# Hybrid decoder: retention, latent attention, delta rule, block attention and routed experts

A Trainium2 kernel in raw Bass, and a series of changes to it. Each change is traced through the code, then its result is given.

The sync engine streams weight units into a 12-slot ring, and the tensor engine multiplies them against activations held in SBUF. Products of `narrow` rotate through PSUM banks 0 to 3, counted by `tile_done` when written and by one `evacuated` semaphore per bank when stored. Banks 4 to 7 serve attention scores, transposes, norm sums, the delta-rule products and the expert sums. The scalar engine does activations and stores, the vector engine does elementwise work and residual adds, and GpSimd builds the attention bias with DMAs. All ordering across engines, and most of it within the vector engine, comes from hand-placed semaphore counts, with tile numbers that the tensor, scalar and vector programs each keep for themselves.

## The inputs

The reference program's inputs, by name, type and shape:

~~~text
x: float32 [1, 256, 1024]
meta: float32 [16, 1024]
norm_mix_g: float32 [2, 1024]
norm_ffn_g: float32 [2, 1024]
ret_w_in: float32 [1, 1024, 6144]
ret_gn_g: float32 [1, 2048]
ret_w_o: float32 [1, 2048, 1024]
mla_norm_kv_g: float32 [1024]
mla_w_kv_a: float32 [1024, 576]
mla_kv_a_norm_g: float32 [512]
mla_w_kv_b: float32 [512, 2048]
mla_w_q_a: float32 [1, 1024, 768]
mla_q_a_norm_g: float32 [1, 768]
mla_w_q_b: float32 [1, 768, 1536]
mla_w_o: float32 [1, 1024, 1024]
ffn_w1: float32 [2, 1024, 2816]
ffn_w3: float32 [2, 1024, 2816]
ffn_w2: float32 [2, 2816, 1024]
final_g: float32 [1024]
c_2: float32 [1, 1024]
rel_bias_2: float32 [32, 8]
final_norm_w_2: float32 [1024]
norm1_w_2: float32 [1, 1024]
norm2_w_2: float32 [1, 1024]
w_mod_2: float32 [1, 1024, 6144]
b_mod_2: float32 [1, 6144]
w_in_2: float32 [1, 1024, 5640]
conv_w_2: float32 [1, 4, 1536]
a_log_2: float32 [1, 4]
dt_bias_2: float32 [1, 4]
onorm_w_2: float32 [1, 128]
w_up_a_2: float32 [1, 512, 1024]
w_up_b_2: float32 [1, 512, 1024]
w_out_2: float32 [1, 1024, 1024]
w_rg_2: float32 [1, 1024, 4]
b_rg_2: float32 [1, 4]
w_re_2: float32 [1, 1024, 32]
b_re_2: float32 [1, 32]
w_e_gate_2: float32 [1, 4, 8, 1024, 256]
w_e_up_2: float32 [1, 4, 8, 1024, 256]
w_e_down_2: float32 [1, 4, 8, 256, 1024]
~~~

## The kernel

This version passes the check below. Parts that the changes do not touch are left out, as marked.

~~~python
from contextlib import ExitStack
import numpy as np
import concourse.bass as bass
from concourse import mybir
F32 = mybir.dt.float32
ALU = mybir.AluOpType
ACT = mybir.ActivationFunctionType
AX = mybir.AxisListType.X
P = 128
D = 1024
DT = D // P
META, SEQ = 16, 256
T0 = META + SEQ
TOK = [(0, META), (META, META + P), (META + P, T0)]
PAD = P - META
CHUNK = 64
RMS_EPS, GN_EPS = 1e-6, 1e-5
NEG = -1e30
RH, RDK, RDV = 4, 256, 512
MH, NOPE, ROPE = 8, 128, 64
QR, KVR = 768, 512
QT, KVT = QR // P, KVR // P
FF = 2816
FT = FF // P
AH, AHD = 8, 64
BH, BHD = 4, 128
CONV = 4
NG, EPG, EF = 4, 8, 256
NE = NG * EPG
BUCKETS = 32
MODS = 6
UB = 8
UNIT = UB * P
SLOTS = 12
BANKS = 4
VEC = {}
# ... lines 37 to 43 left out
NVEC = _at
TAB = {}
_at = 0
SC_W = T0 + SEQ + P
MLA_W = (META + P) + T0
MOBA_W = P + SEQ
# ... lines 50 to 54 left out
NTAB = _at
UNITS = (MODS * D * D + D * (2 * RH * RDK + 2 * RH * RDV) + RH * RDV * D + D * (KVR + P) + D * QR + KVR * MH * 256
         + QR * MH * (NOPE + ROPE) + D * D + 2 * 3 * D * FF
         + D * (3 * 512 + 3 * 512 + 512 + 2 * D) + 2 * 512 * D + D * D + NE * 3 * D * EF) // (P * UNIT)
def constants():
    f = np.float32
    tab = np.zeros((P, NTAB), f)
    def put(name, a, rows=P):
        tab[:rows, TAB[name]:TAB[name] + a.shape[1]] = a
# ... lines 64 to 100 left out
    put("iota", np.broadcast_to(np.tile(np.arange(8), 2), (P, 16)))
# ... lines 102 to 142 left out
def vectors(i):
# ... lines 144 to 147 left out
    w36 = np.concatenate([i["w_rg_2"][0], i["w_re_2"][0]], axis=1)
    b36 = np.concatenate([i["b_rg_2"][0], i["b_re_2"][0]])
    parts = [cols(i["c_2"]), cols(i["b_mod_2"][0]), cols(i["norm_mix_g"][0]), cols(i["norm_ffn_g"][0]),
             cols(i["ret_gn_g"][0]), cols(i["mla_norm_kv_g"]), cols(i["norm_mix_g"][1]), cols(i["mla_kv_a_norm_g"]),
             cols(i["mla_q_a_norm_g"][0]), cols(i["norm_ffn_g"][1]), cols(i["final_g"]), cols(i["norm1_w_2"][0]),
             cols(i["norm2_w_2"][0]), cols(i["final_norm_w_2"]), cols(i["onorm_w_2"][0]), conv,
             rep(np.tile(i["a_log_2"][0], 2)), rep(np.tile(i["dt_bias_2"][0], 2)), rep(np.tile(b36, 2)),
             rows(i["w_in_2"][0][:, 3584:3592]), rows(w36)]
    return np.concatenate(parts, axis=1)
def build(nc, weights, vectors_in, tables_in, tokens_in, rel_bias, skew, out):
    with ExitStack() as ctx:
        def sb(name, *shape):
            return ctx.enter_context(nc.sbuf_tensor(name, list(shape), F32))
        def sem(name):
            return ctx.enter_context(nc.semaphore(name))
        ring = sb("ring", P, SLOTS, UNIT)
        vec = sb("vec", P, NVEC)
        tab = sb("tab", P, NTAB)
        h = sb("h", P, DT, T0)
# ... lines 167 to 219 left out
        NP = 2 * BH
        LT = carve(NP, P)
        X = carve(NP, P)
        Y = carve(NP, P)
        TM = carve(NP, P)
        PT = carve(NP, P)
        decT = carve(NP, P)
        ML = carve(NP, P)
        def problems(a):
            return a.rearrange("p a (t b) -> p (a t) b", t=2)
# ... lines 230 to 266 left out
        SM = dict(c=0, g=16, beta=24, b=40, a=48, sp=56, ea=64, G=72, R=80, H=88, eG=104, eR=112, eH=120, abs=136, bg=144)
        G_COL = [(p % 2) * BH + p // 2 for p in range(2 * BH)]
        def M(name, k=0, n=1):
            return small[:, SM[name] + k:SM[name] + k + n]
        bank = [ctx.enter_context(nc.psum_tensor(f"bank{n}", [P, 512], F32)) for n in range(8)]
        def V(name, k=0, n=1):
            return vec[:, VEC[name] + k:VEC[name] + k + n]
        def C(name, k=0, n=P, rows=P):
            return tab[0:rows, TAB[name] + k:TAB[name] + k + n]
# ... lines 276 to 285 left out
        def S(name):
            if name not in made:
                made[name] = sem(name)
            return made[name]
        def done(n):
            return n + 1
        def freed(n):
            return n // BANKS + 1
        def wait_stored(eng, n):
            eng.wait_ge(evacuated[n % BANKS], freed(n))
# ... lines 296 to 321 left out
        XC = slice(META, T0)
        ALL = slice(0, T0)
        block = ctx.enter_context(nc.Block())
        @block.sync
        def _(sp):
            def load(slot, unit):
                sp.dma_start(ring[:, slot, :], unit).then_inc(slot_loaded[slot], 16)
            for s in range(SLOTS):
                load(s, weights[s])
            rounds = UNITS // SLOTS
            with sp.Fori(1, rounds) as r:
                for s in range(SLOTS):
                    sp.wait_ge(unit_begun, (r - 1) * SLOTS + s + 2)
                    load(s, weights[bass.ds(r * SLOTS + s, 1)].rearrange("a p n -> (a p) n"))
            for u in range(rounds * SLOTS, UNITS):
                sp.wait_ge(unit_begun, u - SLOTS + 2)
                load(u % SLOTS, weights[u])
            for k in range(DT):
                sp.wait_ge(normed, norm_out["final2"] + k + 1)
                sp.dma_start(out[:, k, :], hn[:, k, 0:SEQ]).then_inc(S("out_stored"), 16)
            sp.wait_ge(S("out_stored"), 16 * DT)
        @block.gpsimd
        def _(pool):
            nc.gpsimd.memset(relb[:, :], NEG).then_inc(S("rel_zeroed"), 1)
            pool.wait_ge(S("rel_zeroed"), 1)
            pool.dma_start(relb[0:BUCKETS, :], rel_bias).then_inc(rel_loaded, 16)
            pool.wait_ge(S("bias_row"), AH)
            pool.dma_start(skew.rearrange("a p x -> p a x"), bias_w).then_inc(S("skew_written"), 16)
            pool.wait_ge(S("skew_written"), 16)
            pool.wait_ge(S("ret_out"), 4 * RH)
            flat = P * 512
            for a in range(AH):
                for off, lo, n in ((255, 0, P), (127, P, SEQ)):
                    pool.dma_start(bias_a[:, a, lo:lo + n],
                                   bass.AP(skew.tensor, a * flat + off, [[511, P], [1, n]])).then_inc(S("bias_loaded"), 16)
            pool.wait_ge(S("bias_loaded"), 16 * 2 * AH)
        @block.tensor
        def _(pe):
            mm = nc.tensor.matmul
            pos = [0, 0]
            def weight(k_offset=0, turn=None, per_turn=0):
                blk = pos[0]
                pos[0] += 1
                unit, place = divmod(blk, UB)
                slot = unit % SLOTS
                if place == 0:
                    want = 16 * (unit // SLOTS + 1)
                    pe.wait_ge(slot_loaded[slot], want if turn is None else turn * (16 * per_turn) + want)
                return ring[:, slot, place * P:(place + 1) * P], place == 0
            def narrow(K, moving, cols, ready=None, turn=None, tiles_per_turn=0, rounds_per_turn=0):
                t = pos[1]
                pos[1] += 1
                dst = bank[t % BANKS]
                if t >= BANKS:
                    want = freed(t - BANKS)
                    pe.wait_ge(evacuated[t % BANKS],
                               want if turn is None else turn * (tiles_per_turn // BANKS) + want)
                for k in range(K):
                    if ready:
                        ready(k)
                    w, first = weight(turn=turn, per_turn=rounds_per_turn)
                    last = mm(dst[:, 0:cols], w, moving(k), start=k == 0, stop=k == K - 1)
                    if first:
                        last.then_inc(unit_begun, 1)
                last.then_inc(tile_done, 1)
# ... lines 387 to 407 left out
            def norm_sum(name, K, cols):
                for k in range(K):
                    pe.wait_ge(squared, norm_sq[name] + k + 1)
                    last = mm(bank[7][:, 0:cols], ones, sq[:, k, 0:cols], start=k == 0, stop=k == K - 1)
                last.then_inc(summed, 1)
            def normed_ready(name, extra=0):
                return lambda k: pe.wait_ge(normed, norm_out[name] + extra + k + 1)
# ... lines 415 to 426 left out
            mm(bank[0][:, 64:65], ones, small[:, 0:1], start=True, stop=True,
               skip_group_check=True).then_inc(tile_done, 1)
            pe.wait_ge(rel_loaded, 16)
            for a in range(AH):
# ... lines 431 to 486 left out
            def feed_forward(layer, src, cols):
                name = f"ffn{layer}"
                norm_sum(name, DT, cols)
                ready = normed_ready(name)
                for k in range(DT):
                    ready(k)
                turns = 2 * FT // SLOTS
                start = list(pos)
                with pe.Fori(0, turns) as r:
                    for t in range(SLOTS):
                        narrow(DT, lambda k: src(hn, k), cols, turn=r, tiles_per_turn=SLOTS, rounds_per_turn=1)
                pos[0] = start[0] + turns * SLOTS * UB
                pos[1] = start[1] + turns * SLOTS
                for t in range(turns * SLOTS, 2 * FT):
                    narrow(DT, lambda k: src(hn, k), cols)
                for t in range(DT):
                    narrow(FT, lambda k: ff_act[:, k, 0:cols], cols,
                           (lambda k: wait_stored(pe, at[name] + 2 * k + 1)) if t == 0 else None)
            feed_forward(0, lambda a, k: a[:, k, :], T0)
            norm_sum("mix1", DT, T0)
            for t in range(KVT + 1):
                narrow(DT, lambda k: kvn[:, k, :], T0, normed_ready("mix1") if t == 0 else None)
            for t in range(QT):
                narrow(DT, lambda k: hn[:, k, XC], SEQ, normed_ready("mix1", DT) if t == 0 else None)
            norm_sum("ckv", KVT, T0)
            norm_sum("cq", QT, SEQ)
            for t in range(MH):
                narrow(KVT, lambda k: ckv[:, k, :], T0, normed_ready("ckv") if t == 0 else None)
            for g in range(2):
                wide(KVT, lambda k: ckv[:, k, :], TOK)
            for t in range(MH + 4):
                narrow(QT, lambda k: cq[:, k, :], SEQ, normed_ready("cq") if t == 0 else None)
            def attention(tag, heads, score, put):
                for i in range(heads + 1):
                    if i < heads:
                        score(i, bank[4 + i % 2]).then_inc(S(tag + "_scored"), 1)
                    if i >= 1:
                        j = i - 1
                        pe.wait_ge(S(tag + "_p"), i)
                        if j:
                            pe.wait_ge(S(tag + "_pt"), j)
                        put(j)
            def mla_score(i, dst):
# ... lines 530 to 540 left out
                return last
            def values(tag, j, pv, v_cols, meta, rows):
                key0 = META if meta else 0
                second = key0 + P
                nc.tensor.transpose(bank[6][:, 0:P], pv[:, key0:key0 + P], ident)
                nc.tensor.transpose(bank[6][:, P:2 * P], pv[:, second + key0:second + key0 + P], ident)
                last = nc.tensor.transpose(bank[6][:, 2 * P:3 * P], pv[:, second + key0 + P:second + key0 + 2 * P], ident)
                last.then_inc(S(tag + "_turned"), 1)
                if meta:
                    if j:
                        pe.wait_ge(S(tag + "_ptm"), j)
                    nc.tensor.transpose(bank[7][0:META, 0:P], pv[:, 0:META], ident)
                    nc.tensor.transpose(bank[7][0:META, P:2 * P], pv[:, second:second + META],
                                        ident).then_inc(S(tag + "_turnedm"), 1)
                t = pos[1]
                pos[1] += 1
                wait_stored(pe, t - BANKS)
                dst = bank[t % BANKS]
                pe.wait_ge(S(tag + "_pt"), j + 1)
                pt = pt_m if meta else pt_a
                v = v_m if meta else v_a
                o = 1 if meta else 0
                mm(dst[rows, 0:SEQ], v[:, o, v_cols], pt[:, 0, 0:SEQ], start=True, stop=False, skip_group_check=True)
                last = mm(dst[rows, P:SEQ], v[:, o + 1, v_cols], pt[:, 0, SEQ:3 * P], start=False, stop=not meta,
                          skip_group_check=True)
                if meta:
                    pe.wait_ge(S(tag + "_ptm"), j + 1)
                    last = mm(dst[rows, 0:SEQ], v[0:META, 0, v_cols], pt_meta[0:META, 0, :], start=False, stop=True,
                              skip_group_check=True)
                last.then_inc(tile_done, 1)
            def mla_values(j):
                if j == 0:
                    wait_stored(pe, at["vm"] + 5)
                values("mla", j, p_m[:, j % 2, :], slice(j * P, (j + 1) * P), True, slice(0, P))
            attention("mla", MH, mla_score, mla_values)
            for t in range(DT):
                narrow(MH, lambda k: o_m[:, k, :], SEQ,
                       (lambda k: wait_stored(pe, at["am"] + k)) if t == 0 else None)
            feed_forward(1, lambda a, k: a[:, k, XC], SEQ)
            norm_sum("final", DT, SEQ)
            norm_sum("n1", DT, SEQ)
            hb = lambda k: hn[:, k, 0:SEQ]
            for k in range(DT):
                pe.wait_ge(S("hb_ready"), k + 1)
            for tt in range(2):
                for k in range(DT):
                    last = mm(bank[4][:, 8 * tt:8 * tt + 8], hn[:, k, tt * P:(tt + 1) * P], V("wba", 8 * k, 8),
                              start=k == 0, stop=k == DT - 1)
            last.then_inc(S("ba_done"), 1)
            for t in range(12):
# ... lines 591 to 597 left out
            for p in range(NP):
                last = mm(bank[6 + p // 4][:, (p % 4) * P:(p % 4 + 1) * P],
                          M("g", G_COL[p]).to_broadcast([P, P]), C("upto"), start=True, stop=True)
            last.then_inc(S("row_g"), 1)
            for p in range(NP):
                last = mm(bank[4 + p // 4][:, (p % 4) * P:(p % 4 + 1) * P],
# ... lines 604 to 609 left out
            pe.wait_ge(S("beta_rows"), 1)
            pe.wait_ge(S("exp_rows"), 1)
            for j in range(4):
                last = mm(bank[4 + j][:, :], ones, l2sq[:, j * 512:(j + 1) * 512], start=True, stop=True)
# ... lines 614 to 641 left out
            for lv in range(6):
                pe.wait_ge(S("ml_ready"), lv + 1)
                for half in range(2):
                    if lv and half == 0:
                        pe.wait_ge(S("inv_ready"), lv)
                    for p in range(4 * half, 4 * half + 4):
                        last = mm(bank[4 + half][:, (p % 4) * P:(p % 4 + 1) * P], ML[:, p, :],
# ... lines 649 to 665 left out
                narrow(DT, hb, SEQ)
            pe.wait_ge(S("inv_ready"), 6)
            for p in range(NP):
                last = mm(bank[4 + p // 4][:, (p % 4) * P:(p % 4 + 1) * P], Y[:, p, :], v_tok[:, p, :],
# ... lines 670 to 676 left out
            for c in range(4):
# ... lines 678 to 691 left out
                for a in range(BH):
                    dst = bank[5][:, a * CHUNK:(a + 1) * CHUNK]
                    if c:
                        mm(dst, st[:, a, :], qg[:, 2 * a + tt, rows], start=True, stop=False)
                    last = mm(dst, vn[rows, a, :], PT[rows, 2 * a + tt, rows], start=c == 0, stop=True)
                last.then_inc(S("ob_done"), 1)
                if c < 3:
                    for a in range(BH):
                        last = mm(bank[6][:, a * P:(a + 1) * P], kd[rows, 2 * a + tt, :], vn[rows, a, :],
                                  start=True, stop=True)
                    last.then_inc(S("ds_done"), 1)
            assert pos[1] == at["aa"]
            pe.wait_ge(S("ob_squared"), 1)
            for j in range(2):
                last = mm(bank[4 + j][:, :], ones, obsq[:, j * 512:(j + 1) * 512], start=True, stop=True)
            last.then_inc(S("ob_summed"), 1)
            def moba_score(i, dst):
                if i == 0:
                    wait_stored(pe, at["qka"] + 7)
                    pe.wait_ge(S("ob_rooted"), 1)
                if i >= 2:
                    pe.wait_ge(S("moba_p"), i - 1)
                r = slice(AHD * (i % 2), AHD * (i % 2) + AHD)
                mm(dst[:, 0:P], q_a[r, i // 2, 0:P], q_a[r, 4 + i // 2, 0:P], start=True, stop=True)
                return mm(dst[:, P:MOBA_W], q_a[r, i // 2, P:SEQ], q_a[r, 4 + i // 2, :], start=True, stop=True)
            def moba_values(j):
                if j == 0:
                    wait_stored(pe, at["va"] + 1)
                values("moba", j, p_a[:, j % 2, :], slice(j // 2 * P, (j // 2 + 1) * P), False, slice(0, P))
            attention("moba", AH, moba_score, moba_values)
            for k in range(4):
                wait_stored(pe, at["aa"] + 2 * k + 1)
            for t in range(DT):
                narrow(4, lambda k: o_a[:, k, :], SEQ)
                narrow(4, lambda k: o_b[:, k, :], SEQ,
                       (lambda k: pe.wait_ge(S("ob_ready"), 1)) if t == 0 else None)
            for t in range(DT):
                narrow(DT, lambda k: m_up[:, k, :], SEQ,
                       (lambda k: pe.wait_ge(S("m_ready"), k + 1)) if t == 0 else None)
            norm_sum("n2", DT, SEQ)
            for k in range(DT):
                pe.wait_ge(S("hb_ready"), DT + k + 1)
            for tt in range(2):
                for k in range(DT):
                    last = mm(bank[4][:, 36 * tt:36 * tt + 36], hn[:, k, tt * P:(tt + 1) * P], V("w36", 36 * k, 36),
                              start=k == 0, stop=k == DT - 1)
            last.then_inc(S("logits_done"), 1)
            def expert_in(turn=None):
                for t in range(4):
                    narrow(DT, hb, SEQ, turn=turn, tiles_per_turn=8, rounds_per_turn=1)
            def expert_out(parity, want, turn=None, final=False):
                pe.wait_ge(S("e_act"), want if turn is None else turn * 4 + want)
                for t in range(DT):
                    for k in range(2):
                        w, first = weight(turn=turn, per_turn=1)
                        last = mm(bank[4 + t // 2][:, (t % 2) * SEQ:(t % 2 + 1) * SEQ], w, e_act[:, 2 * parity + k, :],
                                  start=False, stop=final and t % 2 == 1 and k == 1, skip_group_check=True)
                        if first:
                            last.then_inc(unit_begun, 1)
                return last
            expert_in()
            pe.wait_ge(S("comb_ready"), 1)
            for tt in range(2):
                last = nc.tensor.transpose(bank[4][0:NE, tt * P:(tt + 1) * P], comb[:, tt, :], ident)
            last.then_inc(S("comb_turned"), 1)
            pe.wait_ge(S("combT_stored"), 1)
            for e in range(0, NE, 2):
# ... lines 759 to 764 left out
                last.then_inc(S("comb_sum"), 1)
            pe.wait_ge(S("comb_row"), NE // 2)
            for b in range(4, 8):
                mm(bank[b][:, :], zero_w[:, :], C("bucket", 0, 512), start=True, stop=False, skip_group_check=True)
            turns = NE // 2 - 1
            start = list(pos)
            with pe.Fori(0, turns) as r:
                for j in range(2):
                    expert_in(turn=r)
                    expert_out(j, 2 * (j + 1), turn=r)
            pos[0] = start[0] + turns * SLOTS * UB
            pos[1] = start[1] + turns * 8
            expert_in()
            expert_out(0, 2 * (NE - 1))
            expert_out(1, 2 * NE, final=True).then_inc(S("moe_done"), 1)
            pe.wait_ge(S("moe_added"), DT)
            norm_sum("final2", DT, SEQ)
        @block.scalar
        def _(act):
            fn = nc.scalar.activation
            act.dma_start(vec[:, :], vectors_in).then_inc(vec_loaded, 16)
            act.dma_start(h[:, :, :], tokens_in).then_inc(tok_loaded, 16)
            act.dma_start(tab[:, :], tables_in).then_inc(tab_loaded, 16)
            tile = [0]
            def take():
                t = tile[0]
# ... lines 791 to 793 left out
            def norm(name, src, K, cols, width, ready, eps=RMS_EPS):
                for k in range(K):
                    ready(k)
                    fn(sq[:, k, 0:cols], src(k), ACT.Square).then_inc(squared, 1)
                act.wait_ge(summed, norm_no[name] + 1)
                if norm_no[name]:
                    act.wait_ge(normed, norm_out[norm_k[norm_no[name] - 1][0]] + 1)
                fn(rms[:, 0:cols], bank[7][:, 0:cols], ACT.Sqrt, bias=eps_col(eps), scale=1.0 / width).then_inc(rooted, 1)
            def eps_col(eps):
                return eps_t[:, 0:1] if eps == RMS_EPS else eps_t[:, 1:2]
# ... lines 804 to 814 left out
            def gn_root(hh):
                act.wait_ge(S("gn_var"), hh + 1)
                fn(rms[:, :], bank[7][:, 0:T0], ACT.Sqrt, bias=eps_col(GN_EPS), scale=1.0 / RDV).then_inc(S("gn_root"), 1)
# ... lines 818 to 833 left out
            def feed_forward(layer, first_tile, cols, src):
                name = f"ffn{layer}"
                res = at["wo0"] if layer == 0 else at["wo1"]
                norm(name, src, DT, cols, D, lambda k: wait_stored(act, res + k))
                assert at[name] == first_tile
                turns = 2 * FT // SLOTS
                def gate(pair, turn=None):
                    t = first_tile + 2 * pair
                    more = lambda n, per: n if turn is None else turn * per + n
                    act.wait_ge(tile_done, more(done(t), SLOTS))
                    act.wait_ge(evacuated[(t + 1) % BANKS], more(freed(t + 1) - 1, SLOTS // BANKS))
                    fn(ff_gate[:, pair % 2, 0:cols], bank[t % BANKS][:, 0:cols], ACT.Silu).then_inc(evacuated[t % BANKS], 1)
                with act.Fori(0, turns) as r:
                    for j in range(SLOTS // 2):
                        gate(j, r)
                for pair in range(turns * SLOTS // 2, FT):
                    gate(pair)
            feed_forward(0, at["ffn0"], T0, lambda k: h[:, k, :])
            norm("mix1", lambda k: h[:, k, :], DT, T0, D, lambda k: wait_stored(act, at["down0"] + k))
            tile[0] = at["kva"]
            for t in range(KVT):
                src, free = take()
                fn(ckv[:, t, :], src[:, 0:T0], ACT.Copy).then_inc(free, 1)
            tile[0] = at["qa"]
            for t in range(QT):
                src, free = take()
                fn(cq[:, t, :], src[:, 0:SEQ], ACT.Copy).then_inc(free, 1)
            norm("ckv", lambda k: ckv[:, k, :], KVT, T0, KVR, lambda k: wait_stored(act, at["kva"] + k))
# ... lines 862 to 872 left out
            def attention(tag, heads, probs, parts, stat, pt, store):
                for i in range(heads + 1):
                    if i < heads:
                        act.wait_ge(S(tag + "_max"), i + 1)
                        s = stat(i)
                        for j, (lo, hi) in enumerate(parts):
                            a = probs[:, i % 2, lo:hi]
                            last = fn(a, a, ACT.Exp, bias=s[:, 2 + j:3 + j], accum_out=s[:, 4 + j:5 + j])
                        last.then_inc(S(tag + "_exp"), 1)
                    if i >= 1:
                        j = i - 1
                        act.wait_ge(S(tag + "_turned"), j + 1)
                        fn(pt[:, 0, :], bank[6][:, 0:3 * P], ACT.Copy).then_inc(S(tag + "_pt"), 1)
                        store(j)
            tile[0] = at["am"]
            def mla_store(j):
                src, free = take()
                fn(o_m[:, j, :], src[:, 0:SEQ], ACT.Copy).then_inc(free, 1)
            attention("mla", MH, p_m, [(0, META + P), (META + P, MLA_W)], lambda i: stats[:, 8 * i:8 * i + 8],
                      pt_m, mla_store)
            feed_forward(1, at["ffn1"], SEQ, lambda k: h[:, k, XC])
            norm("final", lambda k: h[:, k, XC], DT, SEQ, D, lambda k: wait_stored(act, at["down1"] + k))
            def shifted(name, shift, ready):
                norm(name, lambda k: h[:, k, XC], DT, SEQ, D, ready)
                for k in range(DT):
                    act.wait_ge(normed, norm_out[name] + k + 1)
                    fn(hn[:, k, 0:SEQ], hn[:, k, 0:SEQ], ACT.Identity,
                       bias=mod[:, shift * DT + k:shift * DT + k + 1]).then_inc(S("hb_ready"), 1)
            wait_stored(act, at["mod"])
            shifted("n1", 0, lambda k: act.wait_ge(normed, norm_out["final"] + k + 1))
            act.wait_ge(S("ba_split"), 1)
            fn(M("beta", 0, 8), M("b", 0, 8), ACT.Sigmoid).then_inc(S("beta_ready"), 1)
# ... lines 905 to 913 left out
            fn(M("eG", 0, 32), M("G", 0, 32), ACT.Exp).then_inc(S("g_exp"), 1)
            act.wait_ge(S("row_g"), 1)
            for j in range(2):
                last = fn(TM[:, 4 * j:4 * j + 4, :], bank[6 + j][:, :].rearrange("p (a b) -> p a b", a=4), ACT.Exp)
            last.then_inc(S("exp_rows"), 1)
            act.wait_ge(S("dec_diff"), 1)
            fn(decT[:, :, :], decT[:, :, :], ACT.Exp).then_inc(S("dec_exp"), 1)
# ... lines 921 to 937 left out
            for t in range(BH):
                src, free = take()
                fn(z_b[:, t, :], src[:, 0:SEQ], ACT.Silu).then_inc(free, 1)
            def gate():
                t = tile[0] - at["gates"]
                src, free = take()
                fn(gates[:, t, :], src[:, 0:SEQ], ACT.Sigmoid).then_inc(free, 1)
# ... lines 945 to 948 left out
            for lv in range(6):
# ... lines 950 to 956 left out
                if lv:
                    gate()
            act.wait_ge(S("u_done"), 1)
            for j in range(2):
                last = fn(u_tok[:, 4 * j:4 * j + 4, :], bank[4 + j][:, :].rearrange("p (a b) -> p a b", a=4), ACT.Copy)
            last.then_inc(S("u_stored"), 1)
            act.wait_ge(S("w_done"), 1)
            for j in range(2):
                last = fn(wT[:, 4 * j:4 * j + 4, :], bank[6 + j][:, :].rearrange("p (a b) -> p a b", a=4), ACT.Copy)
            last.then_inc(S("w_stored"), 1)
            gate()
            assert tile[0] == at["aa"]
            for c in range(4):
                act.wait_ge(S("ob_done"), c + 1)
                fn(o_b[:, :, c * CHUNK:(c + 1) * CHUNK], bank[5][:, 0:BH * CHUNK].rearrange("p (a b) -> p a b", a=BH),
                   ACT.Copy).then_inc(S("ob_stored"), 1)
            act.wait_ge(S("ob_stored"), 4)
            fn(obsq, o_b.rearrange("p a b -> p (a b)"), ACT.Square).then_inc(S("ob_squared"), 1)
            act.wait_ge(S("ob_summed"), 1)
            for j in range(2):
                last = fn(obsq[:, j * 512:(j + 1) * 512], bank[4 + j][:, :], ACT.Sqrt, bias=eps_t[:, 0:1], scale=1.0 / BHD)
# ... lines 978 to 984 left out
            shifted("n2", 3, lambda k: wait_stored(act, at["wout"] + k))
            def gates_of(first, turn=None):
                for f in range(2):
                    t = first + 2 * f
                    act.wait_ge(tile_done, done(t) if turn is None else turn * 8 + done(t))
                    before = freed(t + 1) - 1
                    act.wait_ge(evacuated[(t + 1) % BANKS], before if turn is None else turn * 2 + before)
                    fn(e_gate[:, f, :], bank[t % BANKS][:, 0:SEQ], ACT.Silu).then_inc(evacuated[t % BANKS], 1)
            act.wait_ge(S("group_diff"), 1)
# ... lines 994 to 996 left out
            act.wait_ge(S("comb_turned"), 1)
            fn(combT, bank[4][0:NE, 0:SEQ], ACT.Copy).then_inc(S("combT_stored"), 1)
            for e in range(0, NE, 2):
                act.wait_ge(S("comb_sum"), e // 2 + 1)
# ... lines 1001 to 1006 left out
            gates_of(at["exp"] + 4 * (NE - 1))
            norm("final2", lambda k: h[:, k, XC], DT, SEQ, D, lambda k: act.wait_ge(S("moe_added"), k + 1))
        @block.vector
        def _(dve):
            tt_, ts_, stt = nc.vector.tensor_tensor, nc.vector.tensor_scalar, nc.vector.scalar_tensor_tensor
            steps = [0]
            def link(ins):
                steps[0] += 1
                ins.then_inc(dve_step, 1)
                dve.wait_ge(dve_step, steps[0])
# ... lines 1017 to 1019 left out
            def spread(a, n):
                return a.unsqueeze(1).to_broadcast([a.shape[0], n, a.shape[1]])
            def norm_scale(name, cols):
                dve.wait_ge(rooted, norm_no[name] + 1)
                if norm_no[name]:
                    dve.wait_ge(normed, norm_out[name])
                link(nc.vector.reciprocal(rstd[:, 0:cols], rms[:, 0:cols]))
            def norm_apply(src, dst, gain, K, cols):
                for k in range(K):
                    stt(dst(k), src(k), gain(k), cols, ALU.mult, ALU.mult).then_inc(normed, 1)
# ... lines 1030 to 1063 left out
            def gn_apply(hh):
# ... lines 1065 to 1069 left out
                for d in range(4):
                    t = 4 * hh + d
                    wait_stored(dve, at["gate", hh] + d)
                    stt(o_r[:, t, :], o_r[:, t, :], V("gn", t), gate_r[:, t, :], ALU.mult,
                        ALU.mult).then_inc(S("ret_out"), 1)
# ... lines 1075 to 1087 left out
            def add_tiles(first, cols, dst):
                for k in range(DT):
                    src, free = take(first + k)
                    tt_(dst(k), dst(k), src[:, 0:cols], ALU.add).then_inc(free, 1)
            add_tiles(at["wo0"], T0, lambda k: h[:, k, :])
            def feed_forward(layer, cols, src, dst):
                name = f"ffn{layer}"
                norm_scale(name, cols)
                norm_apply(src, dst, lambda k: V(name, k), DT, rstd[:, 0:cols])
                first = at[name]
                turns = 2 * FT // SLOTS
                def product(pair, turn=None):
                    t = first + 2 * pair + 1
                    more = lambda n, per: n if turn is None else turn * per + n
                    dve.wait_ge(tile_done, more(done(t), SLOTS))
                    dve.wait_ge(evacuated[(t - 1) % BANKS], more(freed(t - 1), SLOTS // BANKS))
                    dst = ff_act[:, pair, 0:cols] if turn is None else \
                        ff_act[:, bass.ds(turn * (SLOTS // 2) + pair, 1), 0:cols].rearrange("p a b -> p (a b)")
                    tt_(dst, ff_gate[:, pair % 2, 0:cols], bank[t % BANKS][:, 0:cols],
                        ALU.mult).then_inc(evacuated[t % BANKS], 1)
                with dve.Fori(0, turns) as r:
                    for j in range(SLOTS // 2):
                        product(j, r)
                for pair in range(turns * SLOTS // 2, FT):
                    product(pair)
            feed_forward(0, T0, lambda k: h[:, k, :], lambda k: hn[:, k, :])
            add_tiles(at["down0"], T0, lambda k: h[:, k, :])
            norm_scale("mix1", T0)
            norm_apply(lambda k: h[:, k, :], lambda k: kvn[:, k, :], lambda k: V("kv", k), DT, rstd[:, :])
            norm_apply(lambda k: h[:, k, :], lambda k: hn[:, k, :], lambda k: V("mix1", k), DT, rstd[:, :])
            def rotate(src, free, dst, c0, cols):
                c, s = C("cos_m", c0, cols), C("sin_m", c0, cols)
                tt_(mrope_t[:, 0, 0:cols], src[:, 0:cols], c, ALU.mult)
                for q in range(4):
                    of, to = slice(32 * q, 32 * q + 32), slice(32 * (q ^ 1), 32 * (q ^ 1) + 32)
                    last = tt_(mrope_t[to, 1, 0:cols], src[of, 0:cols], s[of], ALU.mult)
                last.then_inc(free[0], 1)
# ... lines 1125 to 1163 left out
            def mla_front(i, src, dst):
                return stt(dst, src[:, 0:MLA_W], scale, C("mask", 0, MLA_W), ALU.mult, ALU.add)
# ... lines 1166 to 1168 left out
                    dve.wait_ge(tile_done, done(at["am"] + j - 1))
                nc.vector.tensor_copy(pt_meta[0:META, 0, :], bank[7][0:META, 0:SEQ]).then_inc(S("mla_ptm"), 1)
            attention("mla", MH, mla_front, p_m, [(0, META + P), (META + P, MLA_W)],
                      lambda i: stats[:, 8 * i:8 * i + 8], mla_turned)
            add_tiles(at["wo1"], SEQ, lambda k: h[:, k, XC])
            feed_forward(1, SEQ, lambda k: h[:, k, XC], lambda k: hn[:, k, XC])
            add_tiles(at["down1"], SEQ, lambda k: h[:, k, XC])
            norm_scale("final", SEQ)
            norm_apply(lambda k: h[:, k, XC], lambda k: h[:, k, XC], lambda k: V("final", k), DT, rstd[:, 0:SEQ])
            norm_scale("n1", SEQ)
            norm_apply(lambda k: h[:, k, XC], lambda k: hn[:, k, 0:SEQ],
                       lambda k: mod[:, DT + k:DT + k + 1], DT, rstd[:, 0:SEQ])
            nc.vector.memset(raw_b[:, :, 0:CONV - 1], 0.0)
            dve.wait_ge(S("ba_done"), 1)
            ba = bank[4][:, 0:16].rearrange("p (t c) -> p t c", t=2)
            two = lambda a: a.rearrange("p (t c) -> p t c", t=2)
            nc.vector.tensor_copy(two(M("b", 0, 8)), ba[:, :, 0:BH])
            link(tt_(two(M("a", 0, 8)), ba[:, :, BH:2 * BH], two(V("dt", 0, 8)), ALU.add))
            stt(M("abs", 0, 8), M("a", 0, 8), -1.0, M("a", 0, 8), ALU.mult, ALU.max).then_inc(S("ba_split"), 1)
            dve.wait_ge(S("beta_ready"), 1)
            dve.wait_ge(S("softplus_ln"), 1)
            link(stt(M("sp", 0, 8), M("a", 0, 8), 0.0, M("sp", 0, 8), ALU.max, ALU.add))
            stt(M("g", 0, 8), M("sp", 0, 8), -1.0, M("ea", 0, 8), ALU.mult, ALU.mult).then_inc(S("g_ready"), 1)
            dve.wait_ge(S("g_summed"), 1)
            link(nc.vector.tensor_copy(M("G", 0, 8), bank[5][:, 0:8]))
            tt_(M("R", 0, 8), bank[5][:, 8:16], M("G", 0, 8), ALU.subtract)
            nc.vector.tensor_copy(M("H", 0, 16), bank[5][:, 16:32]).then_inc(S("g_stored"), 1)
            dve.wait_ge(S("g_exp"), 1)
            link(tt_(M("bg", 0, 8), M("beta", 0, 8), M("eG", 0, 8), ALU.mult))
            dve.wait_ge(S("exp_rows"), 1)
            for p in range(NP):
                last = ts_(decT[:, p, :], bank[6 + p // 4][:, (p % 4) * P:(p % 4 + 1) * P], M("G", G_COL[p]), 0.0,
                           ALU.subtract, ALU.min)
            last.then_inc(S("dec_diff"), 1)
            dve.wait_ge(S("dec_exp"), 1)
            link(tt_(decT[:, :, :], decT[:, :, :], spread(C("upto"), NP), ALU.mult))
            dve.wait_ge(S("row_beta"), 1)
            def half(a, j):
                return a[:, 4 * j:4 * j + 4, :]
            def psum(b):
                return bank[b][:, :].rearrange("p (a b) -> p a b", a=4)
# ... lines 1210 to 1231 left out
                .then_inc(S("l2_done"), 1)
            dve.wait_ge(S("gram_done"), 1)
            for j in range(2):
                last = tt_(half(LT, j), half(LT, j), psum(4 + j), ALU.mult)
            last.then_inc(S("lt_ready"), 1)
            dve.wait_ge(S("qk_done"), 1)
            for j in range(2):
                last = tt_(half(PT, j), half(decT, j), psum(6 + j), ALU.mult)
            last.then_inc(S("pt_ready"), 1)
            tt_(qg, qg, TM[:, :, :], ALU.mult)
            dve.wait_ge(S("k_turned"), 1)
            dve.wait_ge(S("v_turned"), 1)
            dve.wait_ge(S("conv_silu"), 12)
            for dst, first, name in ((k_tok, 4, "bg"), (kd, 4, "eR"), (v_tok, 6, "beta")):
                per = M(name, 0, 8).rearrange("p (t a) -> p a t", t=2)
                for j in range(2):
                    last = tt_(half(dst, j).rearrange("p (a t) b -> p a t b", t=2),
                               psum(first + j).rearrange("p (a t) b -> p a t b", t=2),
                               per[:, 2 * j:2 * j + 2, :].unsqueeze(3).to_broadcast([P, 2, 2, P]), ALU.mult)
            last.then_inc(S("tok_ready"), 1)
            def level(lv):
                tt_(ML[:, :, :], LT[:, :, :], spread(C("level", lv * P), NP), ALU.mult).then_inc(S("ml_ready"), 1)
            dve.wait_ge(S("lt_ready"), 1)
            level(0)
            for lv in range(6):
                dve.wait_ge(S("mx_done"), lv + 1)
                if lv == 0:
                    dve.wait_ge(S("ml_ready"), 1)
                    tt_(Y[:, :, :], spread(ident, NP), ML[:, :, :], ALU.subtract)
                    for j in range(2):
                        last = tt_(half(X, j), spread(ident, 4), psum(4 + j), ALU.subtract)
                    last.then_inc(S("inv_ready"), 1)
                    dve.wait_ge(S("inv_ready"), 1)
                    level(1)
                    continue
                if lv < 5:
                    level(lv + 1)
                dve.wait_ge(S("dy_done"), lv)
                if lv < 5:
                    dve.wait_ge(S("dx_done"), lv)
                for j in range(2):
                    last = tt_(half(Y, j), half(Y, j), psum(6 + j), ALU.subtract)
                if lv < 5:
                    for j in range(2):
                        last = tt_(half(X, j), half(X, j), psum(4 + j), ALU.subtract)
                last.then_inc(S("inv_ready"), 1)
            dve.wait_ge(S("u_stored"), 1)
            for c in range(4):
# ... lines 1280 to 1304 left out
            def moba_front(i, src, dst):
                return stt(dst, src[:, 0:MOBA_W], AHD ** -0.5, bias_a[:, i, :], ALU.mult, ALU.add)
# ... lines 1307 to 1328 left out
            def per_token(a, n):
                return a.unsqueeze(2).to_broadcast([P, 2, n])
            def first_of_max(values, n, top, hit, first, one, shape):
                link(red(router(top), values, AX, ALU.max))
                link(tt_(shape(hit), values, per_token(router(top), n), ALU.is_equal))
# ... lines 1334 to 1371 left out
            last.then_inc(S("comb_ready"), 1)
            dve.wait_ge(S("comb_row"), NE // 2)
            def expert(first, parity, e=None, turn=None):
                for f in range(2):
                    t = first + 2 * f + 1
# ... lines 1377 to 1383 left out
                for f in range(2):
                    t = first + 2 * f + 1
                    dve.wait_ge(evacuated[t % BANKS], more(freed(t), 2))
                    share = combB[:, e, :] if turn is None else \
                        combB[:, bass.ds(turn * 2 + e, 1), :].rearrange("p a b -> p (a b)")
                    tt_(e_act[:, 2 * parity + f, :], e_tmp[:, f, :], share, ALU.mult).then_inc(S("e_act"), 1)
            expert(at["exp"], 0, e=0)
            with dve.Fori(0, NE // 2 - 1) as r:
                for j in range(2):
                    expert(at["exp"] + 4 * (j + 1), (j + 1) % 2, e=j + 1, turn=r)
            expert(at["exp"] + 4 * (NE - 1), 1, e=NE - 1)
            dve.wait_ge(S("moe_done"), 1)
            for k in range(DT):
                stt(h[:, k, XC], bank[4 + k // 2][:, (k % 2) * SEQ:(k % 2 + 1) * SEQ],
                    mod[:, 5 * DT + k:5 * DT + k + 1], h[:, k, XC], ALU.mult, ALU.add).then_inc(S("moe_added"), 1)
            norm_scale("final2", SEQ)
            norm_apply(lambda k: h[:, k, XC], lambda k: hn[:, k, 0:SEQ], lambda k: V("final2", k), DT, rstd[:, 0:SEQ])
def kernel(**inputs):
# ... lines 1402 to 1413 left out
    args = [nc.dram_tensor(name, a.shape, F32, kind="ExternalInput").ap() for name, a in arrays.items()]
    skew = nc.dram_tensor("skew", (AH, P, 512), F32, kind="Internal").ap()
    out = nc.dram_tensor("out", (P, DT, SEQ), F32, kind="ExternalOutput").ap()
# ... lines 1417 to 1421 left out
~~~

## The check

Each version is built for the chip and then run in the instruction-level simulator with its race detector on. The run must end, and the outputs must be finite and agree with the reference within bounds. A version can fail by a data race (a PSUM bank conflict among them), a semaphore race, a deadlock, NaN or inf, wrong values, a read of memory that it has not written, or a refusal by the build. The simulator fills memory that was never written with NaN and refuses most reads of bytes that still belong to an earlier tile.

## Change 1, to the kernel above

~~~diff
--- before.py
+++ after.py
@@ -745,7 +745,7 @@
                     for k in range(2):
                         w, first = weight(turn=turn, per_turn=1)
                         last = mm(bank[4 + t // 2][:, (t % 2) * SEQ:(t % 2 + 1) * SEQ], w, e_act[:, 2 * parity + k, :],
-                                  start=False, stop=final and t % 2 == 1 and k == 1, skip_group_check=True)
+                                  start=False, stop=False, skip_group_check=True)
                         if first:
                             last.then_inc(unit_begun, 1)
                 return last
~~~

The change makes every matmul in `expert_out` pass `stop=False`, where the last ones into each bank used to pass `stop=True`. Two things are to be checked: whether the sums in `bank[4]` to `bank[7]` are complete and readable after `moe_done` with no matmul carrying `stop=True`, and whether `norm_sum("final2")` opens its own group in `bank[7]` independently of that flag.

Before the expert loops, `mm(bank[b][:, :], zero_w[:, :], C("bucket", 0, 512), start=True, stop=False, skip_group_check=True)` writes all 512 columns of banks 4 to 7. Their written bits are set, so every matmul of `expert_out`, with `start=False`, adds. The former flag was set only for odd `t`, which is columns 256 to 511. Columns 0 to 255, which the vector program reads for even `k`, never carried it. The Trainium skill (PSUM — Partial Sum Buffer) states that `last_mm` has no observable effect and that matmuls complete in program order. `moe_done` is attached to the last matmul, so all sums are in place when it rises.

`norm_sum("final2")` writes `bank[7][:, 0:cols]` with `cols` at 256. That is the half of `t` = 6, whose matmuls passed `stop=False` before the diff too. `pe.wait_ge(S("moe_added"), DT)` holds it until all 8 vector reads are done. Its first matmul has `start=True`, which clears the bank's bits and overwrites. The norm needs nothing from the removed flag.

Verdict: it passes the check.

Result: the version passed the check.

## Change 2, on top of change 1

~~~diff
--- before.py
+++ after.py
@@ -154,7 +154,7 @@
              rep(np.tile(i["a_log_2"][0], 2)), rep(np.tile(i["dt_bias_2"][0], 2)), rep(np.tile(b36, 2)),
              rows(i["w_in_2"][0][:, 3584:3592]), rows(w36)]
     return np.concatenate(parts, axis=1)
-def build(nc, weights, vectors_in, tables_in, tokens_in, rel_bias, skew, out):
+def build(nc, weights, vectors_in, tables_in, tokens_in, rel_bias, skew, out, stop_after=99):
     with ExitStack() as ctx:
         def sb(name, *shape):
             return ctx.enter_context(nc.sbuf_tensor(name, list(shape), F32))
@@ -503,6 +503,8 @@
                     narrow(FT, lambda k: ff_act[:, k, 0:cols], cols,
                            (lambda k: wait_stored(pe, at[name] + 2 * k + 1)) if t == 0 else None)
             feed_forward(0, lambda a, k: a[:, k, :], T0)
+            if stop_after < 1:
+                return
             norm_sum("mix1", DT, T0)
             for t in range(KVT + 1):
                 narrow(DT, lambda k: kvn[:, k, :], T0, normed_ready("mix1") if t == 0 else None)
@@ -578,6 +580,8 @@
                        (lambda k: wait_stored(pe, at["am"] + k)) if t == 0 else None)
             feed_forward(1, lambda a, k: a[:, k, XC], SEQ)
             norm_sum("final", DT, SEQ)
+            if stop_after < 2:
+                return
             norm_sum("n1", DT, SEQ)
             hb = lambda k: hn[:, k, 0:SEQ]
             for k in range(DT):
@@ -700,7 +704,7 @@
                         last = mm(bank[6][:, a * P:(a + 1) * P], kd[rows, 2 * a + tt, :], vn[rows, a, :],
                                   start=True, stop=True)
                     last.then_inc(S("ds_done"), 1)
-            assert pos[1] == at["aa"]
+            narrow(DT, hb, SEQ)
             pe.wait_ge(S("ob_squared"), 1)
             for j in range(2):
                 last = mm(bank[4 + j][:, :], ones, obsq[:, j * 512:(j + 1) * 512], start=True, stop=True)
@@ -717,7 +721,8 @@
             def moba_values(j):
                 if j == 0:
                     wait_stored(pe, at["va"] + 1)
-                values("moba", j, p_a[:, j % 2, :], slice(j // 2 * P, (j // 2 + 1) * P), False, slice(0, P))
+                r = AHD * (j % 2)
+                values("moba", j, p_a[:, j % 2, :], slice(j * AHD, (j + 1) * AHD), False, slice(r, r + AHD))
             attention("moba", AH, moba_score, moba_values)
             for k in range(4):
                 wait_stored(pe, at["aa"] + 2 * k + 1)
@@ -739,7 +744,7 @@
             def expert_in(turn=None):
                 for t in range(4):
                     narrow(DT, hb, SEQ, turn=turn, tiles_per_turn=8, rounds_per_turn=1)
-            def expert_out(parity, want, turn=None, final=False):
+            def expert_out(parity, want, turn=None):
                 pe.wait_ge(S("e_act"), want if turn is None else turn * 4 + want)
                 for t in range(DT):
                     for k in range(2):
@@ -776,8 +781,7 @@
             pos[1] = start[1] + turns * 8
             expert_in()
             expert_out(0, 2 * (NE - 1))
-            expert_out(1, 2 * NE, final=True).then_inc(S("moe_done"), 1)
-            pe.wait_ge(S("moe_added"), DT)
+            expert_out(1, 2 * NE).then_inc(S("moe_done"), 1)
             norm_sum("final2", DT, SEQ)
         @block.scalar
         def _(act):
@@ -849,6 +853,8 @@
                 for pair in range(turns * SLOTS // 2, FT):
                     gate(pair)
             feed_forward(0, at["ffn0"], T0, lambda k: h[:, k, :])
+            if stop_after < 1:
+                return
             norm("mix1", lambda k: h[:, k, :], DT, T0, D, lambda k: wait_stored(act, at["down0"] + k))
             tile[0] = at["kva"]
             for t in range(KVT):
@@ -892,6 +898,8 @@
                       pt_m, mla_store)
             feed_forward(1, at["ffn1"], SEQ, lambda k: h[:, k, XC])
             norm("final", lambda k: h[:, k, XC], DT, SEQ, D, lambda k: wait_stored(act, at["down1"] + k))
+            if stop_after < 2:
+                return
             def shifted(name, shift, ready):
                 norm(name, lambda k: h[:, k, XC], DT, SEQ, D, ready)
                 for k in range(DT):
@@ -964,8 +972,6 @@
             for j in range(2):
                 last = fn(wT[:, 4 * j:4 * j + 4, :], bank[6 + j][:, :].rearrange("p (a b) -> p a b", a=4), ACT.Copy)
             last.then_inc(S("w_stored"), 1)
-            gate()
-            assert tile[0] == at["aa"]
             for c in range(4):
                 act.wait_ge(S("ob_done"), c + 1)
                 fn(o_b[:, :, c * CHUNK:(c + 1) * CHUNK], bank[5][:, 0:BH * CHUNK].rearrange("p (a b) -> p a b", a=BH),
@@ -1112,6 +1118,8 @@
                     product(pair)
             feed_forward(0, T0, lambda k: h[:, k, :], lambda k: hn[:, k, :])
             add_tiles(at["down0"], T0, lambda k: h[:, k, :])
+            if stop_after < 1:
+                return
             norm_scale("mix1", T0)
             norm_apply(lambda k: h[:, k, :], lambda k: kvn[:, k, :], lambda k: V("kv", k), DT, rstd[:, :])
             norm_apply(lambda k: h[:, k, :], lambda k: hn[:, k, :], lambda k: V("mix1", k), DT, rstd[:, :])
@@ -1175,6 +1183,8 @@
             add_tiles(at["down1"], SEQ, lambda k: h[:, k, XC])
             norm_scale("final", SEQ)
             norm_apply(lambda k: h[:, k, XC], lambda k: h[:, k, XC], lambda k: V("final", k), DT, rstd[:, 0:SEQ])
+            if stop_after < 2:
+                return
             norm_scale("n1", SEQ)
             norm_apply(lambda k: h[:, k, XC], lambda k: hn[:, k, 0:SEQ],
                        lambda k: mod[:, DT + k:DT + k + 1], DT, rstd[:, 0:SEQ])
@@ -1195,7 +1205,7 @@
             nc.vector.tensor_copy(M("H", 0, 16), bank[5][:, 16:32]).then_inc(S("g_stored"), 1)
             dve.wait_ge(S("g_exp"), 1)
             link(tt_(M("bg", 0, 8), M("beta", 0, 8), M("eG", 0, 8), ALU.mult))
-            dve.wait_ge(S("exp_rows"), 1)
+            dve.wait_ge(S("row_g"), 1)
             for p in range(NP):
                 last = ts_(decT[:, p, :], bank[6 + p // 4][:, (p % 4) * P:(p % 4 + 1) * P], M("G", G_COL[p]), 0.0,
                            ALU.subtract, ALU.min)
@@ -1238,6 +1248,7 @@
             for j in range(2):
                 last = tt_(half(PT, j), half(decT, j), psum(6 + j), ALU.mult)
             last.then_inc(S("pt_ready"), 1)
+            dve.wait_ge(S("exp_rows"), 1)
             tt_(qg, qg, TM[:, :, :], ALU.mult)
             dve.wait_ge(S("k_turned"), 1)
             dve.wait_ge(S("v_turned"), 1)
@@ -1261,7 +1272,6 @@
                     for j in range(2):
                         last = tt_(half(X, j), spread(ident, 4), psum(4 + j), ALU.subtract)
                     last.then_inc(S("inv_ready"), 1)
-                    dve.wait_ge(S("inv_ready"), 1)
                     level(1)
                     continue
                 if lv < 5:
~~~

The change adds `stop_after` returns, puts a `narrow` in place of a tensor-side assert, drops a scalar `gate()`, narrows the `moba_values` rows, and moves or removes waits on `moe_added`, `exp_rows` and `inv_ready`. Two things are to be checked: whether `narrow` and `gate()` still agree on tile numbers up to `at["aa"]`, and whether `bank[7]` is fully read before `norm_sum("final2")` writes it.

`assert pos[1] == at["aa"]` held where `narrow(DT, hb, SEQ)` now stands, so the tensor program goes on to `at["aa"] + 1`. The scalar program loses one `take()` and stops at `at["aa"] - 1`, leaving a gate tile unfreed. That is one fault.

Between the matmul that raises `moe_done` and the first matmul of `norm_sum("final2")` only the wait on `squared` is left. Its first matmul needs one square, hence `moe_added` at 1, while steps `k` = 6 and 7 read `bank[7]`. That is another, and `level(1)` has also lost its wait.

All three come after the row sums. There `row_g` rises once, behind the matmuls into banks 6 and 7. The scalar program passes `act.wait_ge(S("row_g"), 1)` and reads `bank[6 + j][:, :]` into `TM`. The vector program now passes `dve.wait_ge(S("row_g"), 1)` and reads `bank[6 + p // 4]` into `decT`. The wait on `exp_rows`, raised by the second `ACT.Exp`, has moved below `pt_ready`. Nothing orders the two readers of bank 6 on the same 128 partitions, and two reads of one bank also collide. This race is met first.

Verdict: it fails with a data race.

Result: the version failed with a data race.

~~~text
PsumBankConflict: PSUM bank conflict (core 0): Activation READ(bank6) and the earlier DVE READ(bank6) both use PSUM bank 6, partitions 0-31, and nothing orders them: the earlier instruction is DVE instruction #357 and engine Activation is only synchronized with DVE instructions through #352. Two engines may not access one 2048-byte PSUM bank within the same 32-partition quadrant at the same time, reads included and whether or not their bytes overlap (here partitions 0-127 on DVE and 0-127 on Activation): the bank is one single-ported RAM per partition and the hardware does not arbitrate. On trn2 the NEFF runs to completion and NRT reports TRAINIUM_NC_ERROR_TYPE_PSUM_COLLISION (NRT_EXEC_COMPLETED_WITH_ERR, code 1004), a colliding read can return corrupted data and a colliding Activation or DVE write is mostly dropped; measured for every pairing of a PE write, an Activation read or write and a DVE read or write in one block, clean across quadrants and across banks. Order the two with a semaphore wait, or put them on different banks. (neuron-cc's scheduler fences such pairs, in a pass concourse does not run; Tile serializes the accesses to each PSUM bank.)
[cut]
~~~

## Change 3, on top of change 1

~~~diff
--- before.py
+++ after.py
@@ -154,7 +154,7 @@
              rep(np.tile(i["a_log_2"][0], 2)), rep(np.tile(i["dt_bias_2"][0], 2)), rep(np.tile(b36, 2)),
              rows(i["w_in_2"][0][:, 3584:3592]), rows(w36)]
     return np.concatenate(parts, axis=1)
-def build(nc, weights, vectors_in, tables_in, tokens_in, rel_bias, skew, out):
+def build(nc, weights, vectors_in, tables_in, tokens_in, rel_bias, skew, out, stop_after=99):
     with ExitStack() as ctx:
         def sb(name, *shape):
             return ctx.enter_context(nc.sbuf_tensor(name, list(shape), F32))
@@ -503,6 +503,8 @@
                     narrow(FT, lambda k: ff_act[:, k, 0:cols], cols,
                            (lambda k: wait_stored(pe, at[name] + 2 * k + 1)) if t == 0 else None)
             feed_forward(0, lambda a, k: a[:, k, :], T0)
+            if stop_after < 1:
+                return
             norm_sum("mix1", DT, T0)
             for t in range(KVT + 1):
                 narrow(DT, lambda k: kvn[:, k, :], T0, normed_ready("mix1") if t == 0 else None)
@@ -578,6 +580,8 @@
                        (lambda k: wait_stored(pe, at["am"] + k)) if t == 0 else None)
             feed_forward(1, lambda a, k: a[:, k, XC], SEQ)
             norm_sum("final", DT, SEQ)
+            if stop_after < 2:
+                return
             norm_sum("n1", DT, SEQ)
             hb = lambda k: hn[:, k, 0:SEQ]
             for k in range(DT):
@@ -739,7 +743,7 @@
             def expert_in(turn=None):
                 for t in range(4):
                     narrow(DT, hb, SEQ, turn=turn, tiles_per_turn=8, rounds_per_turn=1)
-            def expert_out(parity, want, turn=None, final=False):
+            def expert_out(parity, want, turn=None):
                 pe.wait_ge(S("e_act"), want if turn is None else turn * 4 + want)
                 for t in range(DT):
                     for k in range(2):
@@ -776,8 +780,7 @@
             pos[1] = start[1] + turns * 8
             expert_in()
             expert_out(0, 2 * (NE - 1))
-            expert_out(1, 2 * NE, final=True).then_inc(S("moe_done"), 1)
-            pe.wait_ge(S("moe_added"), DT)
+            expert_out(1, 2 * NE).then_inc(S("moe_done"), 1)
             norm_sum("final2", DT, SEQ)
         @block.scalar
         def _(act):
@@ -849,6 +852,8 @@
                 for pair in range(turns * SLOTS // 2, FT):
                     gate(pair)
             feed_forward(0, at["ffn0"], T0, lambda k: h[:, k, :])
+            if stop_after < 1:
+                return
             norm("mix1", lambda k: h[:, k, :], DT, T0, D, lambda k: wait_stored(act, at["down0"] + k))
             tile[0] = at["kva"]
             for t in range(KVT):
@@ -892,6 +897,8 @@
                       pt_m, mla_store)
             feed_forward(1, at["ffn1"], SEQ, lambda k: h[:, k, XC])
             norm("final", lambda k: h[:, k, XC], DT, SEQ, D, lambda k: wait_stored(act, at["down1"] + k))
+            if stop_after < 2:
+                return
             def shifted(name, shift, ready):
                 norm(name, lambda k: h[:, k, XC], DT, SEQ, D, ready)
                 for k in range(DT):
@@ -1112,6 +1119,8 @@
                     product(pair)
             feed_forward(0, T0, lambda k: h[:, k, :], lambda k: hn[:, k, :])
             add_tiles(at["down0"], T0, lambda k: h[:, k, :])
+            if stop_after < 1:
+                return
             norm_scale("mix1", T0)
             norm_apply(lambda k: h[:, k, :], lambda k: kvn[:, k, :], lambda k: V("kv", k), DT, rstd[:, :])
             norm_apply(lambda k: h[:, k, :], lambda k: hn[:, k, :], lambda k: V("mix1", k), DT, rstd[:, :])
@@ -1175,6 +1184,8 @@
             add_tiles(at["down1"], SEQ, lambda k: h[:, k, XC])
             norm_scale("final", SEQ)
             norm_apply(lambda k: h[:, k, XC], lambda k: h[:, k, XC], lambda k: V("final", k), DT, rstd[:, 0:SEQ])
+            if stop_after < 2:
+                return
             norm_scale("n1", SEQ)
             norm_apply(lambda k: h[:, k, XC], lambda k: hn[:, k, 0:SEQ],
                        lambda k: mod[:, DT + k:DT + k + 1], DT, rstd[:, 0:SEQ])
~~~

The change adds a `stop_after` parameter with early returns on three engines, drops the `final` parameter, and removes the tensor engine's wait on `moe_added` before `norm_sum("final2")`. Two things are to be checked: whether every vector read of `bank[7]` for `moe_added` is ordered before `norm_sum("final2")` writes that bank, and whether the default `stop_after` leaves all three engines running past every return.

`expert_out(1, 2 * NE).then_inc(S("moe_done"), 1)` is now followed directly by `norm_sum("final2", DT, SEQ)`. After `moe_done` the vector program takes 8 steps. Step `k` reads `bank[4 + k // 2]` and adds 1 to `moe_added`, so `bank[7]` is read at steps 6 and 7. The scalar program squares block `k` once `moe_added` is `k + 1`. The first matmul of the norm waits only for the square of block 0, so the chain behind it reaches vector step 0 and no further. That matmul writes `bank[7][:, 0:256]`, the very columns that step 6 reads.

The default is 99, and both `99 < 1` and `99 < 2` are false. The unchanged call in `kernel` fitted a signature without this parameter, so it cannot set it. All six returns stay untaken. `final` was already unused in the version it starts from.

The write of `bank[7]` by the tensor engine is therefore unordered against the vector read at step 6. On a chip the two can collide in that bank.

Verdict: it fails with a data race.

Result: the version failed with a data race.

~~~text
PsumBankConflict: PSUM bank conflict (core 0): PE WRITE(bank7) and the earlier DVE READ(bank7) both use PSUM bank 7, partitions 0-31, and nothing orders them: the earlier instruction is DVE instruction #735 and engine PE is only synchronized with DVE instructions through #729. Two engines may not access one 2048-byte PSUM bank within the same 32-partition quadrant at the same time, reads included and whether or not their bytes overlap (here partitions 0-127 on DVE and 0-127 on PE): the bank is one single-ported RAM per partition and the hardware does not arbitrate. On trn2 the NEFF runs to completion and NRT reports TRAINIUM_NC_ERROR_TYPE_PSUM_COLLISION (NRT_EXEC_COMPLETED_WITH_ERR, code 1004), a colliding read can return corrupted data and a colliding Activation or DVE write is mostly dropped; measured for every pairing of a PE write, an Activation read or write and a DVE read or write in one block, clean across quadrants and across banks. Order the two with a semaphore wait, or put them on different banks. (neuron-cc's scheduler fences such pairs, in a pass concourse does not run; Tile serializes the accesses to each PSUM bank.)
[cut]
~~~

## Change 4, to the kernel above

This one passes the check and is taken as given; later changes start from it.

~~~diff
--- before.py
+++ after.py
@@ -154,7 +154,7 @@
              rep(np.tile(i["a_log_2"][0], 2)), rep(np.tile(i["dt_bias_2"][0], 2)), rep(np.tile(b36, 2)),
              rows(i["w_in_2"][0][:, 3584:3592]), rows(w36)]
     return np.concatenate(parts, axis=1)
-def build(nc, weights, vectors_in, tables_in, tokens_in, rel_bias, skew, out):
+def build(nc, weights, vectors_in, tables_in, tokens_in, rel_bias, skew, out, stop_after=99):
     with ExitStack() as ctx:
         def sb(name, *shape):
             return ctx.enter_context(nc.sbuf_tensor(name, list(shape), F32))
@@ -503,6 +503,8 @@
                     narrow(FT, lambda k: ff_act[:, k, 0:cols], cols,
                            (lambda k: wait_stored(pe, at[name] + 2 * k + 1)) if t == 0 else None)
             feed_forward(0, lambda a, k: a[:, k, :], T0)
+            if stop_after < 1:
+                return
             norm_sum("mix1", DT, T0)
             for t in range(KVT + 1):
                 narrow(DT, lambda k: kvn[:, k, :], T0, normed_ready("mix1") if t == 0 else None)
@@ -578,6 +580,8 @@
                        (lambda k: wait_stored(pe, at["am"] + k)) if t == 0 else None)
             feed_forward(1, lambda a, k: a[:, k, XC], SEQ)
             norm_sum("final", DT, SEQ)
+            if stop_after < 2:
+                return
             norm_sum("n1", DT, SEQ)
             hb = lambda k: hn[:, k, 0:SEQ]
             for k in range(DT):
@@ -849,6 +853,8 @@
                 for pair in range(turns * SLOTS // 2, FT):
                     gate(pair)
             feed_forward(0, at["ffn0"], T0, lambda k: h[:, k, :])
+            if stop_after < 1:
+                return
             norm("mix1", lambda k: h[:, k, :], DT, T0, D, lambda k: wait_stored(act, at["down0"] + k))
             tile[0] = at["kva"]
             for t in range(KVT):
@@ -892,6 +898,8 @@
                       pt_m, mla_store)
             feed_forward(1, at["ffn1"], SEQ, lambda k: h[:, k, XC])
             norm("final", lambda k: h[:, k, XC], DT, SEQ, D, lambda k: wait_stored(act, at["down1"] + k))
+            if stop_after < 2:
+                return
             def shifted(name, shift, ready):
                 norm(name, lambda k: h[:, k, XC], DT, SEQ, D, ready)
                 for k in range(DT):
@@ -1112,6 +1120,8 @@
                     product(pair)
             feed_forward(0, T0, lambda k: h[:, k, :], lambda k: hn[:, k, :])
             add_tiles(at["down0"], T0, lambda k: h[:, k, :])
+            if stop_after < 1:
+                return
             norm_scale("mix1", T0)
             norm_apply(lambda k: h[:, k, :], lambda k: kvn[:, k, :], lambda k: V("kv", k), DT, rstd[:, :])
             norm_apply(lambda k: h[:, k, :], lambda k: hn[:, k, :], lambda k: V("mix1", k), DT, rstd[:, :])
@@ -1175,6 +1185,8 @@
             add_tiles(at["down1"], SEQ, lambda k: h[:, k, XC])
             norm_scale("final", SEQ)
             norm_apply(lambda k: h[:, k, XC], lambda k: h[:, k, XC], lambda k: V("final", k), DT, rstd[:, 0:SEQ])
+            if stop_after < 2:
+                return
             norm_scale("n1", SEQ)
             norm_apply(lambda k: h[:, k, XC], lambda k: hn[:, k, 0:SEQ],
                        lambda k: mod[:, DT + k:DT + k + 1], DT, rstd[:, 0:SEQ])
~~~

## Change 5, on top of change 4

~~~diff
--- before.py
+++ after.py
@@ -721,7 +721,8 @@
             def moba_values(j):
                 if j == 0:
                     wait_stored(pe, at["va"] + 1)
-                values("moba", j, p_a[:, j % 2, :], slice(j // 2 * P, (j // 2 + 1) * P), False, slice(0, P))
+                r = AHD * (j % 2)
+                values("moba", j, p_a[:, j % 2, :], slice(j * AHD, (j + 1) * AHD), False, slice(r, r + AHD))
             attention("moba", AH, moba_score, moba_values)
             for k in range(4):
                 wait_stored(pe, at["aa"] + 2 * k + 1)
~~~

The change makes `moba_values` multiply by one head's `AHD` columns of `v_a` and write only that head's `AHD` partitions of the output bank. Two things are to be checked: whether the code that stores the tile into `o_a` reads only partitions `r` to `r + AHD` for head `j`, and whether the `start=True` matmul covers all partitions and columns onto which the `start=False` matmul accumulates.

`o_a` has 4 blocks and 8 head tiles feed it: the output product waits for `at["aa"] + 2 * k + 1`, two tiles per block. In the version it starts from, `v_cols` covered both heads of a pair, so only the 64 partitions from `AHD * (j % 2)` held head `j`'s probabilities times its own values. The other 64 mixed two heads, and since that version agrees with the reference, none of them remains in `o_a`. `j * AHD` equals `j // 2 * P + AHD * (j % 2)`, so the useful columns land in the same partitions as before. The other partitions keep finite results of earlier `narrow` tiles, which fill all 128, so reading them would meet no unwritten memory.

`rows` is 0 to 63 or 64 to 127, two whole quadrants, and 64 stationary columns match 64 output partitions. The `start=True` matmul writes `dst[rows, 0:SEQ]`, columns 0 to 255. The `start=False` one writes `dst[rows, P:SEQ]`, columns 128 to 255 of the same partitions, so it adds only where the bit was just set.

Verdict: it passes the check.

Result: the version passed the check.

## Change 6, on top of change 4

~~~diff
--- before.py
+++ after.py
@@ -1250,6 +1250,7 @@
             for j in range(2):
                 last = tt_(half(PT, j), half(decT, j), psum(6 + j), ALU.mult)
             last.then_inc(S("pt_ready"), 1)
+            dve.wait_ge(S("exp_rows"), 1)
             tt_(qg, qg, TM[:, :, :], ALU.mult)
             dve.wait_ge(S("k_turned"), 1)
             dve.wait_ge(S("v_turned"), 1)
@@ -1273,7 +1274,6 @@
                     for j in range(2):
                         last = tt_(half(X, j), spread(ident, 4), psum(4 + j), ALU.subtract)
                     last.then_inc(S("inv_ready"), 1)
-                    dve.wait_ge(S("inv_ready"), 1)
                     level(1)
                     continue
                 if lv < 5:
~~~

The change adds a vector wait on `exp_rows` before the multiply of `qg` by `TM`, and removes the vector wait on `inv_ready` before `level(1)`. Two things are to be checked: whether the subtraction that forms `Y` has read `ML` before `level(1)` overwrites it, and whether the first `X` and `Y` writes are ordered before the next pass reads them.

`level(0)` writes `ML` and raises `ml_ready` to 1. In pass `lv == 0` the vector program waits for that, then issues `tt_(Y[:, :, :], spread(ident, NP), ML[:, :, :], ALU.subtract)`, which reads all of `ML`. Two subtractions into `X` follow, the second raising `inv_ready`. Then `level(1)` writes all of `ML`. No wait now stands between the `Y` subtraction and that write, so the semaphores vouch for vector work only through `level(0)`. The added wait on `exp_rows` stands earlier, was already satisfied before `decT` was formed, and orders nothing here.

The next use of `X` and `Y` is covered. The tensor program passes `pe.wait_ge(S("inv_ready"), lv)` in pass 1, and the vector program subtracts again only after `mx_done` 2, `dy_done` 1 and `dx_done` 1.

So `level(1)` overwrites `ML` with no order against the read for `Y`, a data race. The Trainium skill (VectorE: DVE Perf Modes) reports harm for a read after a write with no instruction between. Here a write follows a read with two between, so the detector's rule is what breaks.

Verdict: it fails with a data race.

Result: the version failed with a data race.

~~~text
RaceCondition: Single-core race (core 0)
WRITE(arena) without proper synchronization with prior op READ(arena) which is DVE instruction #428, but this WRITE is only synchronized with DVE instructions through #427.
Prior Instruction I-5949 : DVE TensorTensor wait:S[ml_ready]>=1 out=[dt.float32@arena_set+17444:[[23400, 128], [1, 1024]]] in=[dt.float32@tab_set+4128:[[6192, 128], [0, 8], [1, 128]], dt.float32@arena_set+21540:[[23400, 128], [1, 1024]]] op=AluOpType.subtract 
Current Instruction I-5952 : DVE TensorTensor out=[dt.float32@arena_set+21540:[[23400, 128], [1, 1024]]] in=[dt.float32@arena_set+15396:[[23400, 128], [1, 1024]], dt.float32@tab_set+5024:[[6192, 128], [0, 8], [1, 128]]] op=AluOpType.mult  update:S[ml_ready]++1
~~~
